# Router logits and second-block layer-norm statistics before the MoE: PSUM bank assignment and ordering across ScalarE, TensorE and VectorE

A Trainium2 kernel in raw Bass, reviewed for correctness before it was run.

## The reference

~~~python
import jax, jax.numpy as jnp
from jax import lax
import numpy as np
D_MODEL = 1024
BATCH = 1
SEQ = 256
DEPTH = 2
N_A_LAYERS = DEPTH // 2
N_B_LAYERS = DEPTH - N_A_LAYERS
N_DENSE = (DEPTH + 1) // 2
N_MOE = DEPTH // 2
DN_HEADS = 8
DN_DK = 128
DN_DV = 128
DN_CONV = 4
DN_CHUNK = 64
SW_Q_HEADS = 16
SW_KV_HEADS = 4
SW_HEAD_DIM = 64
SW_WINDOW = 128
SW_BLOCK = 128
D_FF = 2816
N_EXPERTS = 8
TOP_K = 2
D_EXPERT = 2816
DEEP_ALPHA = (2 * DEPTH) ** 0.25
DEEP_BETA = (8 * DEPTH) ** -0.25
LN_EPS = 1e-5
RMS_EPS = 1e-6
kernel_name = "yoco_deltanet_swa_sink_alibi_moe_deepnorm"
def layer_norm(x, g, b):
    xf = x.astype(jnp.float32)
    mu = jnp.mean(xf, axis=-1, keepdims=True)
    xc = xf - mu
    var = jnp.mean(xc * xc, axis=-1, keepdims=True)
    y = xc * lax.rsqrt(var + LN_EPS) * g.astype(jnp.float32) + b.astype(jnp.float32)
    return y.astype(x.dtype)
def l2_normalize(a):
    return a * lax.rsqrt(jnp.sum(a * a, axis=-1, keepdims=True) + RMS_EPS)
def causal_short_conv(x, w):
    K = w.shape[0]
    T = x.shape[1]
    xp = jnp.pad(x, ((0, 0), (K - 1, 0), (0, 0)))
    return sum(xp[:, i:i + T] * w[i] for i in range(K))
def gated_delta_chunked(q, k, v, g, beta):
    B_, T, H, dk = q.shape
    dv = v.shape[-1]
    C = DN_CHUNK
    N = T // C
    def chunks(a):
        a = a.reshape((B_, N, C, H) + a.shape[3:])
        return jnp.moveaxis(a, 3, 1)
    q, k, v, g, beta = chunks(q), chunks(k), chunks(v), chunks(g), chunks(beta)
    G = jnp.cumsum(g, axis=-1)
    idx = jnp.arange(C)
    incl = idx[:, None] >= idx[None, :]
    strict = idx[:, None] > idx[None, :]
    decay = jnp.exp(jnp.where(incl, G[..., :, None] - G[..., None, :], -jnp.inf))
    kb = k * beta[..., None]
    vb = v * beta[..., None]
    L = jnp.where(strict, jnp.einsum('bhncd,bhnsd->bhncs', kb, k) * decay, 0.0)
    eye = jnp.eye(C, dtype=q.dtype)
    rhs = jnp.concatenate([vb, kb * jnp.exp(G)[..., None]], axis=-1)
    sol = lax.linalg.triangular_solve(eye + L, rhs, left_side=True, lower=True,
                                      unit_diagonal=True)
    U = sol[..., :dv]
    W = sol[..., dv:]
    Aqk = jnp.einsum('bhncd,bhnsd->bhncs', q, k) * decay
    qg = q * jnp.exp(G)[..., None]
    kdec = k * jnp.exp(G[..., -1:] - G)[..., None]
    glast = jnp.exp(G[..., -1])
    xs = tuple(jnp.moveaxis(a, 2, 0) for a in (U, W, qg, Aqk, kdec, glast))
    def step(S, inp):
        u, w, qc, aqk, kd, gl = inp
        v_new = u - jnp.einsum('bhck,bhkv->bhcv', w, S)
        o = jnp.einsum('bhck,bhkv->bhcv', qc, S) + jnp.einsum('bhcs,bhsv->bhcv', aqk, v_new)
        S = S * gl[..., None, None] + jnp.einsum('bhck,bhcv->bhkv', kd, v_new)
        return S, o
    S0 = jnp.zeros((B_, H, dk, dv), q.dtype)
    _, o = lax.scan(step, S0, xs)
    return o.transpose(1, 0, 3, 2, 4).reshape(B_, T, H, dv)
def deltanet_mixer(x, w_in, conv_w, a_log, dt_bias, norm_w, w_out):
    B_, T, _ = x.shape
    H, dk, dv = DN_HEADS, DN_DK, DN_DV
    proj = x @ w_in
    n_qkv = 2 * H * dk + H * dv
    qkv = proj[..., :n_qkv]
    z = proj[..., n_qkv:n_qkv + H * dv]
    b_logit = proj[..., n_qkv + H * dv:n_qkv + H * dv + H]
    a_logit = proj[..., n_qkv + H * dv + H:]
    qkv = jax.nn.silu(causal_short_conv(qkv, conv_w)).astype(jnp.float32)
    q = qkv[..., :H * dk].reshape(B_, T, H, dk)
    k = qkv[..., H * dk:2 * H * dk].reshape(B_, T, H, dk)
    v = qkv[..., 2 * H * dk:].reshape(B_, T, H, dv)
    q = l2_normalize(q) * (dk ** -0.5)
    k = l2_normalize(k)
    beta = jax.nn.sigmoid(b_logit.astype(jnp.float32))
    g = -jnp.exp(a_log.astype(jnp.float32)) * jax.nn.softplus(
        a_logit.astype(jnp.float32) + dt_bias.astype(jnp.float32))
    o = gated_delta_chunked(q, k, v, g, beta)
    o = o * lax.rsqrt(jnp.mean(o * o, axis=-1, keepdims=True) + RMS_EPS) * norm_w.astype(jnp.float32)
    o = o * jax.nn.silu(z.reshape(B_, T, H, dv).astype(jnp.float32))
    return o.reshape(B_, T, H * dv).astype(x.dtype) @ w_out
def shared_kv(x, w_kv):
    B_, T, _ = x.shape
    kv = x @ w_kv
    n = SW_KV_HEADS * SW_HEAD_DIM
    k = kv[..., :n].reshape(B_, T, SW_KV_HEADS, SW_HEAD_DIM)
    v = kv[..., n:].reshape(B_, T, SW_KV_HEADS, SW_HEAD_DIM)
    return k, v
def alibi_slopes(n):
    return 2.0 ** (-8.0 * jnp.arange(1, n + 1, dtype=jnp.float32) / n)
def sliding_window_mixer(x, k_sh, v_sh, w_q, sinks, w_out):
    B_, T, _ = x.shape
    Hq, Hk, hd = SW_Q_HEADS, SW_KV_HEADS, SW_HEAD_DIM
    G = Hq // Hk
    W = SW_BLOCK
    nb = T // W
    q = (x @ w_q).astype(jnp.float32).reshape(B_, nb, W, Hk, G, hd) * (hd ** -0.5)
    def band(a):
        a = a.astype(jnp.float32)
        ap = jnp.pad(a, ((0, 0), (W, 0), (0, 0), (0, 0)))
        prev = ap[:, :T].reshape(B_, nb, W, Hk, hd)
        cur = a.reshape(B_, nb, W, Hk, hd)
        return jnp.concatenate([prev, cur], axis=2)
    kb, vb = band(k_sh), band(v_sh)
    s = jnp.einsum('bnqkgd,bnskd->bnkgqs', q, kb)
    qi = jnp.arange(W)
    sj = jnp.arange(2 * W)
    dist = qi[:, None] + W - sj[None, :]
    kpos = jnp.arange(nb)[:, None] * W - W + sj[None, :]
    valid = ((dist >= 0) & (dist < SW_WINDOW))[None] & (kpos >= 0)[:, None, :]
    slopes = alibi_slopes(Hq).reshape(Hk, G)
    s = s - slopes[:, :, None, None] * dist.astype(jnp.float32)
    s = jnp.where(valid[None, :, None, None], s, -jnp.inf)
    sink = sinks.astype(jnp.float32).reshape(Hk, G)[:, :, None, None]
    m = jnp.maximum(jnp.max(s, axis=-1, keepdims=True), sink)
    p = jnp.exp(s - m)
    p = p / (jnp.sum(p, axis=-1, keepdims=True) + jnp.exp(sink - m))
    o = jnp.einsum('bnkgqs,bnskd->bnqkgd', p, vb).reshape(B_, T, Hq * hd)
    return o.astype(x.dtype) @ w_out
def dense_swiglu(x, w_gu, w_down):
    h = x @ w_gu
    gate, up = h[..., :D_FF], h[..., D_FF:]
    return (jax.nn.silu(gate) * up) @ w_down
def moe_swiglu(x, w_router, w_gu, w_down):
    B_, T, D = x.shape
    xt = x.reshape(-1, D)
    logits = (xt @ w_router).astype(jnp.float32)
    top_v, top_i = lax.top_k(logits, TOP_K)
    top_w = jax.nn.softmax(top_v, axis=-1)
    gates = jnp.sum(jax.nn.one_hot(top_i, N_EXPERTS, dtype=jnp.float32) * top_w[..., None], axis=1)
    out = jnp.zeros_like(xt)
    for e in range(N_EXPERTS):
        h = xt @ w_gu[e]
        y = (jax.nn.silu(h[:, :D_EXPERT]) * h[:, D_EXPERT:]) @ w_down[e]
        out = out + gates[:, e:e + 1].astype(xt.dtype) * y
    return out.reshape(B_, T, D)
def setup_inputs(seed: int = 0) -> dict:
    key = jax.random.key(seed)
    ks = jax.random.split(key, 20)
    f32 = jnp.float32
    D = D_MODEL
    def nrm(k, shape, scale):
        return jax.random.normal(k, shape, f32) * scale
    dn_in_width = 2 * DN_HEADS * DN_DK + 2 * DN_HEADS * DN_DV + 2 * DN_HEADS
    dt = jnp.exp(jax.random.uniform(ks[3], (N_A_LAYERS, DN_HEADS), f32,
                                    math_log(1e-3), math_log(1e-1)))
    dt_bias = dt + jnp.log(-jnp.expm1(-dt))
    n_kv = SW_KV_HEADS * SW_HEAD_DIM
    w_k = nrm(ks[7], (D, n_kv), D ** -0.5)
    w_v = nrm(ks[8], (D, n_kv), D ** -0.5 * DEEP_BETA)
    return {
        "x": jax.random.normal(ks[0], (BATCH, SEQ, D), f32),
        "dn_w_in": nrm(ks[1], (N_A_LAYERS, D, dn_in_width), D ** -0.5),
        "dn_conv_w": nrm(ks[2], (N_A_LAYERS, DN_CONV, 2 * DN_HEADS * DN_DK + DN_HEADS * DN_DV), DN_CONV ** -0.5),
        "dn_a_log": jnp.log(jax.random.uniform(ks[4], (N_A_LAYERS, DN_HEADS), f32, 1.0, 16.0)),
        "dn_dt_bias": dt_bias,
        "dn_norm_w": 1.0 + nrm(ks[5], (N_A_LAYERS, DN_DV), 0.02),
        "dn_w_out": nrm(ks[6], (N_A_LAYERS, DN_HEADS * DN_DV, D), (DN_HEADS * DN_DV) ** -0.5 * DEEP_BETA),
        "w_kv_shared": jnp.concatenate([w_k, w_v], axis=1),
        "sw_w_q": nrm(ks[9], (N_B_LAYERS, D, SW_Q_HEADS * SW_HEAD_DIM), D ** -0.5),
        "sw_sinks": nrm(ks[10], (N_B_LAYERS, SW_Q_HEADS), 1.0),
        "sw_w_out": nrm(ks[11], (N_B_LAYERS, SW_Q_HEADS * SW_HEAD_DIM, D), (SW_Q_HEADS * SW_HEAD_DIM) ** -0.5 * DEEP_BETA),
        "ffn_w_gu": nrm(ks[12], (N_DENSE, D, 2 * D_FF), D ** -0.5),
        "ffn_w_down": nrm(ks[13], (N_DENSE, D_FF, D), D_FF ** -0.5 * DEEP_BETA),
        "moe_w_router": nrm(ks[14], (N_MOE, D, N_EXPERTS), D ** -0.5),
        "moe_w_gu": nrm(ks[15], (N_MOE, N_EXPERTS, D, 2 * D_EXPERT), D ** -0.5),
        "moe_w_down": nrm(ks[16], (N_MOE, N_EXPERTS, D_EXPERT, D), D_EXPERT ** -0.5 * DEEP_BETA),
        "ln_g": 1.0 + nrm(ks[17], (DEPTH, 2, D), 0.02),
        "ln_b": nrm(ks[18], (DEPTH, 2, D), 0.02),
    }
def math_log(v):
    return float(np.log(v))
def reference(x, dn_w_in, dn_conv_w, dn_a_log, dn_dt_bias, dn_norm_w, dn_w_out,
              w_kv_shared, sw_w_q, sw_sinks, sw_w_out, ffn_w_gu, ffn_w_down,
              moe_w_router, moe_w_gu, moe_w_down, ln_g, ln_b):
    k_sh, v_sh = None, None
    for layer in range(DEPTH):
        if layer < N_A_LAYERS:
            i = layer
            h = deltanet_mixer(x, dn_w_in[i], dn_conv_w[i], dn_a_log[i], dn_dt_bias[i],
                               dn_norm_w[i], dn_w_out[i])
        else:
            if layer == N_A_LAYERS:
                k_sh, v_sh = shared_kv(x, w_kv_shared)
            i = layer - N_A_LAYERS
            h = sliding_window_mixer(x, k_sh, v_sh, sw_w_q[i], sw_sinks[i], sw_w_out[i])
        x = layer_norm(DEEP_ALPHA * x + h, ln_g[layer, 0], ln_b[layer, 0])
        j = layer // 2
        if layer % 2 == 0:
            h = dense_swiglu(x, ffn_w_gu[j], ffn_w_down[j])
        else:
            h = moe_swiglu(x, moe_w_router[j], moe_w_gu[j], moe_w_down[j])
        x = layer_norm(DEEP_ALPHA * x + h, ln_g[layer, 1], ln_b[layer, 1])
    return x
_drawn_inputs = setup_inputs
def setup_inputs(seed=0):
    import zlib
    import numpy as np
    out = dict(_drawn_inputs(seed))
    spreads = {}
    factors = {'dn_norm_w': 8.0, 'sw_sinks': 4.658}
    for name, (base, spread) in spreads.items():
        noise = np.random.default_rng([zlib.crc32(name.encode()), seed]).standard_normal(out[name].shape)
        drawn = base * np.exp(spread * noise) if base else spread * noise
        out[name] = __import__('jax').numpy.asarray(drawn.astype(out[name].dtype))
    for name, factor in factors.items():
        out[name] = (out[name] * factor).astype(out[name].dtype)
    return out
~~~

## The kernel before

This version failed with a data race:

~~~text
RaceCondition: Single-core race (core 0)
WRITE(ps) without proper synchronization with prior op READ(ps) which is Activation instruction #348, but this WRITE is only synchronized with Activation instructions through #346.
Prior Instruction I-2908 : ACT Activation wait:S[turned]>=17 out=[dt.float32@xTf_set:[[2048, 128], [256, 4], [1, 128]]] in=[dt.float32@ps_set+2048:[[4096, 128], [1, 512]], 0, 1, 0] func=ActivationFunctionType.Copy  update:S[xT_act]++1
Current Instruction I-2912 : ACT Activation wait:S[ln_mean]>=6 out=[dt.float32@ps_set+2048:[[4096, 128], [1, 1024]], dt.float32@lnvr_set+1:[[2, 128], [1, 1]]] in=[dt.float32@x_set+1024:[[2048, 128], [1, 1024]], dt.float32@lnmu32_set+1:[[2, 128], [1, 1]], 0.03125, 0] func=ActivationFunctionType.Square  update:S[ln_square]++1
~~~

Parts that the change does not touch are left out, as marked.

~~~python
from contextlib import ExitStack
import concourse.bass as bass
from concourse import mybir
ALU = mybir.AluOpType
ACT = mybir.ActivationFunctionType
AX = mybir.AxisListType
F32 = mybir.dt.float32
F32R = mybir.dt.float32r
U32 = mybir.dt.uint32
I32 = mybir.dt.int32
P = 128
BIG = 1.0e30
UNIT = 2048
RAW = 6
CUT = 3
AHEAD = 3
def trunk(nc, x_in, w_in, conv_w, a_log, dt_bias, norm_w, w_out, w_kv, w_q, sinks, w_o, w_gu, w_down,
          w_router, moe_gu, moe_down, ln_g, ln_b, out):
    _, T, D = x_in.shape
    NB = T // P
    KD = D // P
    H = a_log.shape[1]
    DK = P
    TAPS = conv_w.shape[1]
    QKV = conv_w.shape[2] // P
    HQ = sinks.shape[1]
    HKV = 4
    GQ = HQ // HKV
    HD = w_kv.shape[1] // (2 * HKV)
    FF = w_down.shape[1]
    FC = FF // 256
    E = w_router.shape[2]
    ALPHA = float(4 ** 0.25)
    assert (T, D, H, FF, E, NB) == (256, 1024, 8, 2816, 8, 2) and HD == 64
    U_QKV = 0
    U_Z = U_QKV + QKV // 2
    U_OUT = U_Z + 4
    U_GU = U_OUT + 4
    U_DOWN = U_GU + 2 * FC
    U_KV = U_DOWN + FC
    U_Q = U_KV + 2
    U_O = U_Q + 4
    U_MOE = U_O + 4
    CHUNKS = FF // 512 + 1
    GU_E = 4 * (CHUNKS - 1) + 2
    PER_E = GU_E + FC
    PER_IT = 2 * PER_E
    TURNS = E // 2
# ... lines 49 to 52 left out
    with ctx:
        def sb(name, shape, dt=F32, where=None):
            return (where or ctx).enter_context(nc.sbuf_tensor(name, shape, dt))
        def sem(name):
            return ctx.enter_context(nc.semaphore(name))
# ... lines 58 to 69 left out
        lnmu = sb("lnmu", [P, NB])
        lnmu32 = sb("lnmu32", [P, NB])
        lnve = sb("lnve", [P, NB])
        lnrs = sb("lnrs", [P, NB])
        ps = ctx.enter_context(nc.psum_tensor("ps", [P, 8, 512], F32))
        with ExitStack() as a:
            Dm = sb("Dm", [P, NB * H, P], where=a)
            DT = sb("DT", [P, NB * H, P], where=a)
# ... lines 78 to 99 left out
            G = sb("G", [P, NB, H], where=a)
# ... lines 101 to 147 left out
        onehT = sb("onehT", [P, NB, P], F32R)
        xTf = sb("xTf", [P, KD, T])
        oneh = sb("oneh", [P, NB, P])
        iota = sb("iota", [P, P])
# ... lines 152 to 163 left out
        tied = sb("tied", [P, NB * E, E])
        lgs = sb("lgs", [P, NB, E])
        rank = sb("rank", [P, NB, E])
        pick = sb("pick", [P, 2, NB, E])
# ... lines 168 to 176 left out
        wgb = sb("wgb", [P, 2, KD, E])
        wsum = sb("wsum", [P, 2, E])
        raw_in = [sem(f"raw_in{i}") for i in range(RAW)]
        hi_ready, lo_ready, unit_used = sem("hi_ready"), sem("lo_ready"), sem("unit_used")
# ... lines 181 to 209 left out
        wg_here, wsum_mm, wsum_here = (sem(n) for n in ("wg_here", "wsum_mm", "wsum_here"))
        xT_act, xT_dve, lg_mm, sel_here, w2_here = (sem(n) for n in ("xT_act", "xT_dve", "lg_mm", "sel_here", "w2_here"))
        w2_arg, pos_mm, route_here = (sem(n) for n in ("w2_arg", "pos_mm", "route_here"))
        oneh_here, row_here, xe_clear, dispatched = (sem(n) for n in ("oneh_here", "row_here", "xe_clear", "dispatched"))
# ... lines 214 to 233 left out
        xe = nc.dram_tensor("xe", [E * 2 * P, D], F32).ap()
        ys = nc.dram_tensor("ys", [E * 2 * P + P, D], F32).ap()
        NO_ROW = E * 2 * P
        xe_v = xe.rearrange("(e q s) d -> q e s d", q=2, s=P)
        ys_v = ys[0:NO_ROW, :].rearrange("(e q s) d -> q e s d", q=2, s=P)
        mdown_v = moe_down[0].rearrange("e (u k p) n -> u e p k n", p=P, k=2)
        fin = xTf[:, :, :].rearrange("p (b k) t -> p b (k t)", b=NB)
        block = ctx.enter_context(nc.Block())
        def slot(buf, j):
# ... lines 243 to 246 left out
        def _(sp_):
# ... lines 248 to 304 left out
            store(3)
            full = sp_.value_load(cint[0:1, 0:1], min_val=0, max_val=T)
            with sp_.If(full > P):
                sp_.wait_ge(out_done, 16 * NB)
                experts(1)
# ... lines 310 to 313 left out
        def _(pool):
# ... lines 315 to 401 left out
            link(pool.iota(iota[:, :], [[1, P]], base=1, channel_multiplier=0, allow_small_or_imprecise_dtypes=True))
            link(pool.memset(xTf[:, 0:4, :], 0.0))
            settle()
            zeros = xTf[:, 0:4, :].rearrange("p k t -> p (k t)").unsqueeze(1)
            pool.dma_start(xe.rearrange("(r s) d -> s r d", s=P), zeros.to_broadcast([P, 2 * E, D])).then_inc(xe_clear, 16)
            pool.dma_start(ys_v[1].rearrange("e s d -> s e d"), zeros.to_broadcast([P, E, D])).then_inc(ys_clear, 16)
            pool.dma_start(ys[NO_ROW - 2 * P:NO_ROW - P, :], xTf[:, 0:4, :].rearrange("p k t -> p (k t)")).then_inc(ys_clear, 16)
            pool.dma_start(ys[NO_ROW:NO_ROW + P, :], xTf[:, 0:4, :].rearrange("p k t -> p (k t)")).then_inc(ys_clear, 16)
            link(pool.memset(last_place[:, :], float(P)))
            select(last_place[:, :], ALU.is_ge, 0.0, E - 2, [[-1, E]], 0)
# ... lines 412 to 464 left out
            norm(3)
            full = pool.value_load(cint[0:1, 0:1], min_val=0, max_val=T)
            with pool.If(full > P):
                gathers(1)
                norm(4)
        Q_BANK = (3, 7)
        O_BANK = (6, 7, 2, 3)
        def scan_moves():
            vn = vb[:, 0, :, :], vb[:, 1, :, :]
            Wt = Dm[:, 0:H, :]
            S = Dm[:, H:2 * H, :]
# ... lines 476 to 478 left out
        def _(act):
# ... lines 480 to 492 left out
            def deviation(i, b, bank):
                act.wait_ge(ln_mean, 2 * i + b + 1)
                act.activation(ps[:, bank + 2 * b:bank + 2 * b + 2, :].rearrange("p b n -> p (b n)"), x[:, b, :], ACT.Square,
                               scale=1.0 / 32, bias=lnmu32[:, b:b + 1], accum_out=lnvr[:, b:b + 1]).then_inc(ln_square, 1)
                act.wait_ge(ln_square, 2 * i + b + 1)
                act.activation(lnve[:, b:b + 1], lnvr[:, b:b + 1], ACT.Copy, bias=1e-5).then_inc(ln_var, 1)
# ... lines 499 to 641 left out
            for u in range(FC - 2):
                cut_hi(U_DOWN + u + AHEAD)
            deviation(1, 0, 0)
            cut_hi(U_DOWN + FC - 2 + AHEAD)
            deviation(1, 1, 0)
            turn(3)
            cut_hi(U_DOWN + FC - 1 + AHEAD)
            cut_hi(U_KV + AHEAD)
            used(U_KV)
            for m in range(2):
                copy(kT2[0:64, 2 * m, 0, :], ps[0:64, m, 0:T]).then_inc(kB_act, 1)
                copy(kT2[64:128, 2 * m, 1, :], ps[0:64, m, 0:T]).then_inc(kB_act, 1)
            cut_hi(U_KV + 1 + AHEAD)
            def queries(u):
                used(U_Q + u)
                for m in range(2):
                    copy(qT[:, 2 * u + m, :], ps[:, Q_BANK[u % 2], m * T:(m + 1) * T],
                         scale=float(HD) ** -0.5).then_inc(qB_here, 1)
            def exps(gi):
                st = gi % 2
                act.wait_ge(sc_max, gi + 1)
                for b in range(NB):
                    for i in range(GQ):
                        s = sS[:, gi % 3, i, 0:P] if b == 0 else sS[:, gi % 3, i, P:3 * P]
                        act.activation(s, s, ACT.Exp, bias=nmax[:, st, b, i:i + 1],
                                       accum_out=ssum[:, st, b, i:i + 1])
                act.activation(ske[:, st, :, :], ske[:, st, :, :], ACT.Exp).then_inc(sc_exp, 1)
            def turn_probs(gi):
                for r in range(3):
                    n_ = 3 * gi + r
                    act.wait_ge(pt_mm, n_ + 1)
                    copy(pT[:, 4 * r:4 * r + 4, :], ps[:, 4 + n_ % 2, :].rearrange("p (h q) -> p h q", h=4)).then_inc(pt_taken, 1)
            def attended(gi):
                act.wait_ge(pv_mm, gi + 1)
                copy(oT_hi[:, 2 * gi:2 * gi + 2, :], ps[:, 6, :].rearrange("p (k t) -> p k t", k=2)).then_inc(pv_hi, 1)
            queries(0)
            cut_hi(U_Q + 0 + AHEAD)
            queries(1)
            exps(0)
            cut_hi(U_Q + 1 + AHEAD)
            queries(2)
            turn_probs(0)
            attended(0)
            exps(1)
            cut_hi(U_Q + 2 + AHEAD)
            queries(3)
            cut_hi(U_Q + 3 + AHEAD)
            turn_probs(1)
            attended(1)
            exps(2)
            cut_hi(U_O + 0 + AHEAD)
            exps(3)
            turn_probs(2)
            attended(2)
            turn_probs(3)
            attended(3)
            cut_hi(U_O + 1 + AHEAD)
            deviation(2, 0, 4)
            cut_hi(U_O + 2 + AHEAD)
            def xT_copy(i):
                act.wait_ge(turned, 16 + i + 1)
                copy(xT_part(xTf, i), ps[:, 4 + i, :].rearrange("p (k t) -> p k t", k=4)).then_inc(xT_act, 1)
            xT_copy(0)
            xT_copy(1)
            deviation(2, 1, 2)
            xT_copy(3)
            cut_hi(U_O + 3 + AHEAD)
            def experts(p):
                base = U_MOE + p * E * PER_E
                def round_xg(s):
                    for i in range(2):
                        act.wait_ge(xg_turned, 2 * s + i + 1)
                        copy(xg_hi[:, 4 * i:4 * i + 4, :], ps[:, 6 + i, :].rearrange("p (k s) -> p k s", k=4)).then_inc(xg_hi_here, 1)
                def round_h(s, c):
                    act.wait_ge(ff_turned, CHUNKS * s + c + 1)
                    n_ = 4 if c < CHUNKS - 1 else 2
                    copy(hE_hi[:, 4 * c:4 * c + n_, :], ps[:, 6 + c % 2, 0:n_ * P].rearrange("p (m s) -> p m s", m=n_)).then_inc(h_hi, 1)
                def turn_of(it, last):
                    for b in range(2):
                        s = E * p + b + 2 * it
                        for l in range(PER_E):
                            j = base + PER_E * b + l
                            if not (last and PER_E * b + l + AHEAD >= PER_IT):
                                cut_hi(j + AHEAD, it)
                            if p == 0 and last and b == 0 and l == GU_E + 8:
                                act.wait_ge(dispatched, 32 * NB)
                                copy(x[:, :, :], x[:, :, :], scale=ALPHA).then_inc(x_scaled, 1)
                            if p == 0 and it == 0 and b == 0 and l == 12:
                                act.wait_ge(onehT_mm, 1)
                                copy(onehT[:, :, :], ps[:, 5, 0:NB * P].rearrange("p (b t) -> p b t", b=NB)).then_inc(y_out, 1)
                            if l < GU_E:
                                c, t, a = chunk_unit(l)
                                if c == CHUNKS - 1 and a == 1:
                                    used(j, it)
                                    act.activation(sgE[:, c % 2, 0:256], ps[:, 2 * (c % 2), 0:256], ACT.Silu).then_inc(silu_here, 1)
                                elif c < CHUNKS - 1 and t == 0 and a == 1:
                                    used(j, it)
                                    act.activation(sgE[:, c % 2, :], ps[:, 2 * (c % 2), :], ACT.Silu).then_inc(silu_here, 1)
                                elif c >= 1 and t == 1 and a == 0:
                                    round_h(s, c - 1)
                            elif l == GU_E:
                                round_h(s, CHUNKS - 2)
                            elif l == GU_E + 2:
                                round_h(s, CHUNKS - 1)
                            elif l == GU_E + 5:
                                if not (last and b == 1):
                                    round_xg(s + 1)
                            elif l == PER_E - 1 and not (p == 0 and last and b == 1):
                                act.wait_ge(y_free, s + 1 - p)
                                used(j, it)
                                copy(ysb[:, :], ps[:, 4:6, :].rearrange("p b n -> p (b n)")).then_inc(y_out, 1)
                                act.wait_ge(y_out, s + 3)
                                act.dma_start(ys_v[p][b + 2 * it], ysb[:, :]).then_inc(y_there, 16)
                if p:
                    for l in range(AHEAD):
                        cut_hi(base + l)
                round_xg(E * p)
                if p == 0:
                    act.wait_ge(w2_arg, 1)
                    act.activation(gw[:, :, 1:2], gw[:, :, 0:1], ACT.Exp).then_inc(w2_here, 1)
                if p:
                    with act.Fori(0, TURNS - 1) as it:
                        turn_of(it, False)
                else:
                    for it in range(TURNS - 1):
                        turn_of(it, False)
                turn_of(TURNS - 1, True)
            experts(0)
            act.wait_ge(route_here, 1)
            full = act.value_load(cint[0:1, 0:1], min_val=0, max_val=T)
            for i in range(2):
                if i == 0:
# ... lines 774 to 777 left out
            for b in range(NB):
                deviation(3, b, 4)
            with act.If(full > P):
                experts(1)
                for b in range(NB):
                    deviation(4, b, 4)
        @block.vector
        def _(dve):
# ... lines 786 to 804 left out
            def norm(i, bank, last=None, summed=None, between=None, risen=None):
                def pair(bank, b):
                    return ps[:, bank + 2 * b:bank + 2 * b + 2, :].rearrange("p b n -> p (b n)")
                def mean(b):
                    if bank is not None:
# ... lines 810 to 813 left out
                        step(dve.scalar_tensor_tensor(out=x[:, b, :], in0=x[:, b, :], scalar=ALPHA, in1=pair(bank, b),
                                                      op0=ALU.mult, op1=ALU.add, accum_out=lnsum[:, b:b + 1]))
                    dve.tensor_scalar(lnmu32[:, b:b + 1], lnsum[:, b:b + 1], -1.0 / (32 * D), None, ALU.mult).then_inc(ln_mean, 1)
                    step(dve.tensor_scalar(lnmu[:, b:b + 1], lnsum[:, b:b + 1], 1.0 / D, None, ALU.mult))
                def centre(b):
# ... lines 819 to 1056 left out
            dve.wait_ge(wsum_mm, 1)
            step(dve.tensor_reduce(wsum[:, :, :], ps[:, 2, 0:2 * KD * E].rearrange("p (i k e) -> p i e k", i=2, k=KD), AX.X, ALU.add))
            dve.tensor_scalar(wsum[:, 0, :], wsum[:, 0, :], 32.0, None, ALU.mult).then_inc(wsum_here, 1)
            dve.wait_ge(sink_here, 16)
            dve.wait_ge(consts, 4)
# ... lines 1062 to 1064 left out
                if gi >= 3:
                    dve.wait_ge(pt_mm, 3 * (gi - 2))
                for i in range(GQ):
                    slope = 2.0 ** (-8.0 * (GQ * gi + i + 1) / HQ)
                    dve.scalar_tensor_tensor(out=sS[:, gi % 3, i, 0:P], in0=dist[:, 0:P], scalar=-slope,
                                             in1=ps[:, 0, i * P:(i + 1) * P], op0=ALU.mult, op1=ALU.add)
                    last = dve.scalar_tensor_tensor(out=sS[:, gi % 3, i, P:3 * P], in0=dist[:, P:3 * P], scalar=-slope,
                                                    in1=ps[:, 1 + i // 2, (i % 2) * T:(i % 2) * T + T],
                                                    op0=ALU.mult, op1=ALU.add)
                last.then_inc(sc_bias, 1)
                dve.wait_ge(sc_bias, gi + 1)
                link(dve.tensor_reduce(smax[:, st, 0, :], sS[:, gi % 3, :, 0:P], AX.X, ALU.max))
                step(dve.tensor_reduce(smax[:, st, 1, :], sS[:, gi % 3, :, P:3 * P], AX.X, ALU.max))
                skb = sk[:, GQ * gi:GQ * gi + GQ].unsqueeze(1).to_broadcast([P, NB, GQ])
                step(dve.tensor_tensor(smax[:, st, :, :], smax[:, st, :, :], skb, ALU.max))
                link(dve.tensor_scalar(nmax[:, st, :, :], smax[:, st, :, :], -1.0, None, ALU.mult))
                dve.tensor_tensor(ske[:, st, :, :], skb, smax[:, st, :, :], ALU.subtract).then_inc(sc_max, 1)
            def probs(gi):
                st = gi % 2
                dve.wait_ge(sc_exp, gi + 1)
                step(dve.tensor_tensor(ssum[:, st, :, :], ssum[:, st, :, :], ske[:, st, :, :], ALU.add))
                step(dve.reciprocal(sinv[:, st, :, :], ssum[:, st, :, :]))
                dve.tensor_tensor(sS[:, gi % 3, :, 0:P], sS[:, gi % 3, :, 0:P], over(sinv[:, st, 0, :]), ALU.mult)
                dve.tensor_tensor(sS[:, gi % 3, :, P:3 * P], sS[:, gi % 3, :, P:3 * P], over(sinv[:, st, 1, :], 2 * P),
                                  ALU.mult).then_inc(sc_prob, 1)
            def attended(gi):
                dve.wait_ge(pv_hi, gi + 1)
                s = slice(2 * gi, 2 * gi + 2)
                dve.tensor_tensor(oT_lo[:, s, :], ps[:, 6, :].rearrange("p (k t) -> p k t", k=2),
                                  oT_hi[:, s, :].bitcast(F32), ALU.subtract).then_inc(pv_lo, 1)
            scores(0)
            cut_lo(U_Q + 0 + AHEAD)
            probs(0)
            scores(1)
            attended(0)
            scores(2)
            probs(1)
            cut_lo(U_Q + 1 + AHEAD)
            scores(3)
            attended(1)
            cut_lo(U_Q + 2 + AHEAD)
            probs(2)
            cut_lo(U_Q + 3 + AHEAD)
            cut_lo(U_O + 0 + AHEAD)
            probs(3)
            attended(2)
            attended(3)
            cut_lo(U_O + 1 + AHEAD)
            def turned_sum():
                dve.wait_ge(turned, 19)
                dve.tensor_copy(xT_part(xTf, 2), ps[:, 6, :].rearrange("p (k t) -> p k t", k=4)).then_inc(xT_dve, 1)
                dve.wait_ge(turned, 20)
            norm(2, 0, U_O + 3, risen=turned_sum)
            each = [P, NB, E]
            square = [P, NB * E, E]
            other = lgs[:, :, :].unsqueeze(2).to_broadcast([P, NB, E, E])
            own = lgs[:, :, :].unsqueeze(3).to_broadcast([P, NB, E, E])
            def by_block(t):
                return t.rearrange("p (b e) f -> p b e f", b=NB)
            dve.wait_ge(consts, 3)
            dve.wait_ge(wsum_here, 1)
            dve.wait_ge(lg_mm, 1)
            link(dve.tensor_copy(lgs[:, 0, :], ps[:, 0, 0:E]))
            dve.wait_ge(lg_mm, 2)
            step(dve.scalar_tensor_tensor(out=lgs[:, 1, :], in0=wsum[:, 0, :], scalar=lnmu32[:, 1:2], in1=ps[:, 0, E:2 * E],
                                          op0=ALU.mult, op1=ALU.add))
            step(dve.scalar_tensor_tensor(out=lgs[:, 1, :], in0=lgs[:, 1, :], scalar=lnrs[:, 1:2], in1=wsum[:, 1, :],
                                          op0=ALU.mult, op1=ALU.add))
            link(dve.tensor_tensor(by_block(tied[:, :, :]), other, own, ALU.is_equal))
            link(dve.tensor_tensor(by_block(beaten[:, :, 0:E]), other, own, ALU.is_gt))
            settle()
            step(dve.tensor_tensor(by_block(beaten[:, :, E:2 * E]), by_block(tied[:, :, :]),
                                   before[:, :, :].unsqueeze(1).to_broadcast([P, NB, E, E]), ALU.mult))
            step(dve.tensor_reduce(rank[:, :, :], by_block(beaten[:, :, :]), AX.X, ALU.add))
            dve.tensor_scalar(sel[:, :, :], rank[:, :, :], 2.0, None, ALU.is_lt).then_inc(sel_here, 1)
            dve.wait_ge(sel_here, 1)
            dve.wait_ge(pos_mm, 1)
            step(dve.tensor_tensor(place[:, :, :], ps[:, 5, 0:NB * E].rearrange("p (b e) -> p b e", b=NB), sel[:, :, :], ALU.mult))
            for b in range(NB):
                last = dve.tensor_scalar(oneh[:, b, :], iota[:, :], place[:, b, 0:1], None, ALU.is_equal)
            last.then_inc(oneh_here, 1)
            cut_lo(U_O + 2 + AHEAD)
            def route():
                for i in range(2):
                    link(dve.tensor_scalar(pick[:, i, :, :], rank[:, :, :], float(i), None, ALU.is_equal))
                settle()
                for i in range(2):
                    link(dve.tensor_tensor(top[:, i, :, :], pick[:, i, :, :], lgs[:, :, :], ALU.mult))
                settle()
                for i in range(2):
                    link(dve.tensor_reduce(m12[:, i, :, :], top[:, i, :, :], AX.X, ALU.add))
                settle()
                dve.tensor_tensor(gw[:, :, 0:1], m12[:, 1, :, :], m12[:, 0, :, :], ALU.subtract).then_inc(w2_arg, 1)
                cut_lo(U_O + 3 + AHEAD)
            def route_rows():
                where = rowno[:, 0, :].rearrange("p (b e) -> p b e", b=NB)
                link(dve.tensor_tensor(where, place[:, :, :], first_row[:, :].unsqueeze(1).to_broadcast(each), ALU.add))
                link(dve.tensor_tensor(stored[:, 0, :, :], place[:, :, :], last_place[:, :].unsqueeze(1).to_broadcast(each), ALU.is_le))
                link(dve.tensor_scalar(stored[:, 1, :, :], place[:, :, :], float(P), None, ALU.is_gt))
                dve.wait_ge(pos_mm, 2)
                link(dve.tensor_reduce(cmax[:, :], ps[:, 4, 2 * E:3 * E], AX.X, ALU.max))
                settle()
                dve.sem_inc(y_out, 1)
                link(dve.tensor_tensor(rowno[:, 1:3, :], stored[:, :, :, :].rearrange("p q b e -> p q (b e)"),
                                       rowno[:, 0:1, :].to_broadcast([P, 2, NB * E]), ALU.mult))
                dve.tensor_copy(cint[:, :], cmax[:, :]).then_inc(route_here, 1)
            def route_sums():
                settle()
                step(dve.tensor_tensor(prow[:, :, :, :].rearrange("p (q i) b e -> p q i (b e)", i=2),
                                       pick[:, :, :, :].rearrange("p i b e -> p i (b e)").unsqueeze(1).to_broadcast([P, 3, 2, NB * E]),
                                       rowno[:, :, :].unsqueeze(2).to_broadcast([P, 3, 2, NB * E]), ALU.mult))
                step(dve.tensor_reduce(psum_row[:, :, :, :], prow[:, :, :, :], AX.X, ALU.add))
                step(dve.tensor_scalar(psum_row[:, :, :, :], psum_row[:, :, :, :], float(NO_ROW), None, ALU.add))
                dve.tensor_copy(row[:, :, :, :], psum_row[:, :, :, :]).then_inc(row_here, 1)
            def route_last():
                for b in range(NB):
                    last = dve.tensor_scalar(oneh7[:, b, :], iota[:, :], place[:, b, E - 1:E], None, ALU.is_equal)
                last.then_inc(oneh7_here, 1)
            def route_gates():
                dve.wait_ge(w2_here, 1)
                step(dve.tensor_scalar(gw[:, :, 2:3], gw[:, :, 1:2], 1.0, None, ALU.add))
                step(dve.reciprocal(gw[:, :, 2:3], gw[:, :, 2:3]))
                step(dve.tensor_tensor(gw[:, :, 3:4], gw[:, :, 1:2], gw[:, :, 2:3], ALU.mult))
                step(dve.tensor_tensor(gpair[:, :, :], pick[:, :, :, E - 1].rearrange("p i b -> p b i"), gw[:, :, 2:4], ALU.mult))
                link(dve.tensor_reduce(g7[:, :, :], gpair[:, :, :], AX.X, ALU.add))
            route_parts = {3: route_rows, 5: route_sums, 7: route_last, 9: route_gates}
            def experts(p):
                base = U_MOE + p * E * PER_E
                def rest_xg(s):
# ... lines 1194 to 1256 left out
            experts(0)
            full = dve.value_load(cint[0:1, 0:1], min_val=0, max_val=T)
            for i in range(2):
                dve.wait_ge(y_hi_here, i + 1)
# ... lines 1261 to 1275 left out
            norm(3, None, None, whole_sum, lambda: add_spread(4, 1, 1))
            with dve.If(full > P):
                experts(1)
                for b in range(NB):
# ... lines 1280 to 1288 left out
        def _(pe):
# ... lines 1290 to 1475 left out
            W_, S_ = Dm[:, 0:H, :], Dm[:, H:2 * H, :]
# ... lines 1477 to 1554 left out
            def queries(gi):
                if gi == 1:
                    pe.wait_ge(vB_here, 1)
                if gi >= 2:
                    pe.wait_ge(qB_here, 2 * gi - 2)
                to_channels(U_Q + gi, [ps[:, Q_BANK[gi % 2], m * T:(m + 1) * T] for m in range(2)])
            def scores(gi):
                pe.wait_ge(qB_here, 2 * gi + 2)
                if gi:
                    pe.wait_ge(sc_bias, gi)
                for i in range(GQ):
                    q = qT[:, 2 * gi + i // 2, :]
                    k = kT2[:, gi, i % 2, :]
                    mm(ps[:, 0, i * P:(i + 1) * P], q[:, 0:P], k[:, 0:P], True, True)
                    last = mm(ps[:, 1 + i // 2, (i % 2) * T:(i % 2) * T + T], q[:, P:T], k, True, True)
                last.then_inc(sc_mm, 1)
            def attend(gi):
                pe.wait_ge(sc_prob, gi + 1)
                for r in range(3):
                    n_ = 3 * gi + r
                    if n_ >= 2:
                        pe.wait_ge(pt_taken, n_ - 1)
                    for i in range(GQ):
                        last = pe.transpose(ps[:, 4 + n_ % 2, i * P:(i + 1) * P], sS[:, gi % 3, i, r * P:(r + 1) * P],
                                            ident[:, :])
                    last.then_inc(pt_mm, 1)
                pe.wait_ge(pt_taken, 3 * gi + 3)
                if gi:
                    pe.wait_ge(pv_lo, gi)
                v = slice(gi * HD, (gi + 1) * HD)
                for i in range(GQ):
                    o = 64 * (i % 2)
                    c = (i // 2) * T
                    mm(ps[o:o + 64, 6, c:c + P], vB[:, 0, v], pT[:, i, :], True, True)
                    mm(ps[o:o + 64, 6, c + P:c + T], vB[:, 0, v], pT[:, 4 + i, :], True, False)
                    last = mm(ps[o:o + 64, 6, c + P:c + T], vB[:, 1, v], pT[:, 8 + i, :], False, True)
                last.then_inc(pv_mm, 1)
            def project_out(u):
                pe.wait_ge(pv_lo, u + 1)
                to_tokens([U_O + u], 2 * u, 2, u == 0, False, halves(0), oT_hi, oT_lo)
            queries(0)
            pe.wait_ge(kB_act, 4)
            pe.wait_ge(kB_dve, 4)
            pe.wait_ge(consts, 4)
            pe.wait_ge(wsum_here, 1)
            scores(0)
            queries(1)
            scores(1)
            queries(2)
            attend(0)
            scores(2)
            queries(3)
            scores(3)
            attend(1)
            pe.wait_ge(sc_bias, 4)
            pe.wait_ge(qB_here, 8)
            project_out(0)
            project_out(1)
            attend(2)
            attend(3)
            pe.wait_ge(pv_lo, HKV)
            to_tokens([U_O + 2, U_O + 3], 4, 2, False, True, halves(0), oT_hi, oT_lo, True)
            def logits(b, ks, weights):
                for k in ks:
                    last = mm(ps[:, 0, E * b:E * b + E], xTf[:, k, b * P:(b + 1) * P], weights[:, k, :], k == 0, k == KD - 1)
                if KD - 1 in ks:
                    last.then_inc(lg_mm, 1)
            def turn_block(b):
                for i in range(2):
                    for q in range(4):
                        k = 4 * i + q
                        last = pe.transpose(ps[:, 4 + 2 * b + i, q * P:(q + 1) * P], x[:, b, k * P:(k + 1) * P], ident[:, :])
                    last.then_inc(turned, 1)
            def full(n_, bank):
                for _ in range(n_):
                    mm(ps[:, bank, :], oT_hi[:, 0, 0:P], oT_hi[:, 0:2, :].rearrange("p k t -> p (k t)"), True, True)
            pe.wait_ge(ln_done[0], 3)
            turn_block(0)
            pe.wait_ge(wr_here, 48)
            pe.wait_ge(xT_act, 1)
            logits(0, range(2), wr)
            pe.wait_ge(ln_mean, 6)
            turn_block(1)
            logits(0, range(2, 4), wr)
            pe.wait_ge(xT_act, 2)
            logits(0, range(4, 8), wr)
            pe.wait_ge(xT_dve, 1)
            logits(1, range(4), wgb[:, 0, :, :])
            pe.wait_ge(xT_act, 3)
            logits(1, range(4, 8), wgb[:, 0, :, :])
            full(7, 1)
            pe.wait_ge(sel_here, 1)
            mm(ps[:, 5, 0:E], tri_incl[:, :], sel[:, 0, :], True, True)
            mm(ps[:, 5, E:2 * E], tri_incl[:, :], sel[:, 1, :], True, False)
            mm(ps[:, 5, E:2 * E], ones[:, :], sel[:, 0, :], False, True).then_inc(pos_mm, 1)
            for b in range(NB):
                last = mm(ps[:, 4, 2 * E:3 * E], ones[:, :], sel[:, b, :], b == 0, b == 1)
            last.then_inc(pos_mm, 1)
            full(2, 1)
            pe.wait_ge(oneh_here, 1)
            for i in range(2):
                for q in range(4):
                    k = 4 * i + q
                    for b in range(NB):
                        last = mm(ps[:, 6 + i, q * P:(q + 1) * P], x[:, b, k * P:(k + 1) * P], oneh[:, b, :], b == 0, b == 1)
                last.then_inc(xg_turned, 1)
            def experts(p):
                base = U_MOE + p * E * PER_E
                def turn_xg(s):
                    pe.wait_ge(gathered, 16 * s)
                    for i in range(2):
                        for q in range(4):
                            k = 4 * i + q
                            last = pe.transpose(ps[:, 6 + i, q * P:(q + 1) * P], xg[:, k * P:(k + 1) * P], ident[:, :])
                        last.then_inc(xg_turned, 1)
                def turn_h(s, c):
                    pe.wait_ge(act_here, CHUNKS * s + c + 3)
                    pe.wait_ge(h_here, CHUNKS * s + c + 1)
                    for m in range(4 if c < CHUNKS - 1 else 2):
                        last = pe.transpose(ps[:, 6 + c % 2, m * P:(m + 1) * P], actE[:, c % 2, m * P:(m + 1) * P], ident[:, :])
                    last.then_inc(ff_turned, 1)
                def last_unit(w_hi, w_lo):
                    for i in range(2):
                        for kk in range(2):
                            k = 2 * FC - 2 + kk
                            for n_, (h, w) in enumerate(((hE_hi, w_hi), (hE_hi, w_lo), (hE_lo, w_hi))):
                                last = mm(ps[:, 4 + i, :], h[:, k, :], w[:, kk, i * 512:(i + 1) * 512], False, kk == 1 and n_ == 2)
                        last.then_inc(y_half if i == 0 else unit_used, 1)
                def turn_of(it, final):
                    for b in range(2):
                        s = E * p + b + 2 * it
                        for l in range(PER_E):
                            j = base + PER_E * b + l
                            if l < GU_E:
                                c, t, a = chunk_unit(l)
                                if l < 2:
                                    pe.wait_ge(xg_here, 2 * s + a + 1)
                                if t == 0 and a == 0:
                                    pe.wait_ge(act_here, CHUNKS * s + c + 1)
                                ready(j, it)
                                w_hi = slot(hi, j).rearrange("p (k n) -> p k n", k=4)
                                w_lo = slot(lo, j).rearrange("p (k n) -> p k n", k=4)
                                dst = ps[:, 2 * (c % 2) + t, :]
                                for kk in range(4):
                                    k = 4 * a + kk
                                    mm(dst, xg_hi[:, k, :], w_hi[:, kk, :], k == 0, False)
                                    mm(dst, xg_hi[:, k, :], w_lo[:, kk, :], False, False)
                                    last = mm(dst, xg_lo[:, k, :], w_hi[:, kk, :], False, k == KD - 1)
                                last.then_inc(unit_used, 1)
                                if c >= 1 and t == 0 and a == 1:
                                    turn_h(s, c - 1)
                                if p == 0 and it == 0 and b == 0 and l == 11:
                                    pe.wait_ge(oneh7_here, 1)
                                    for bb in range(NB):
                                        last = pe.transpose(ps[:, 5, bb * P:(bb + 1) * P], oneh7[:, bb, :], ident[:, :])
                                    last.then_inc(onehT_mm, 1)
                            else:
                                d = l - GU_E
                                pe.wait_ge(h_here, CHUNKS * s + d // 2 + 3)
                                if d == 0:
                                    pe.wait_ge(y_out, s + 2)
                                ready(j, it)
                                w_hi = slot(hi, j).rearrange("p (k n) -> p k n", k=2)
# ... lines 1718 to 1742 left out
            experts(0)
            full = pe.value_load(cint[0:1, 0:1], min_val=0, max_val=T)
            busy(9, 7)
            for i in range(2):
                pe.wait_ge(y_lo_here, i + 1)
                for b in range(NB):
                    mm(ps[:, 2 * b + i, :], onehT[:, b, :], y_hi[:, i, :], True, False)
                    mm(ps[:, 2 * b + i, :], onehT[:, b, :], y_lo[:, i, :], False, True).then_inc(spread, 1)
            with pe.If(full > P):
                pe.wait_ge(spread_added, 4)
                experts(1)
_INS = ["x", "dn_w_in", "dn_conv_w", "dn_a_log", "dn_dt_bias", "dn_norm_w", "dn_w_out", "w_kv_shared", "sw_w_q",
        "sw_sinks", "sw_w_out", "ffn_w_gu", "ffn_w_down", "moe_w_router", "moe_w_gu", "moe_w_down", "ln_g", "ln_b"]
def kernel(**inputs):
# ... lines 1757 to 1761 left out
    for name in _INS:
        a = np.ascontiguousarray(inputs[name])
        arrays[f"in_{name}"] = a
        args.append(nc.dram_tensor(f"in_{name}", a.shape, mybir.dt.from_np(a.dtype), kind="ExternalInput").ap())
    args.append(nc.dram_tensor("out_0", inputs["x"].shape, F32, kind="ExternalOutput").ap())
# ... lines 1767 to 1769 left out
~~~

## The change

The sliding-window layer's output norm is overlapped with the router. Block 0 is transposed after normalisation, while block 1 is transposed raw and its logits are corrected afterwards with `wsum`, `lnmu32` and `lnrs`. The change makes ScalarE wait for its two block-0 transpose copies before its block-1 variance pass reuses banks 4 and 5 as scratch. It also gives each block's logits a bank of its own (0 and 1) and sends the filler matmuls to bank 6.

~~~diff
--- before.py
+++ after.py
@@ -702,8 +702,9 @@
                 act.wait_ge(turned, 16 + i + 1)
                 copy(xT_part(xTf, i), ps[:, 4 + i, :].rearrange("p (k t) -> p k t", k=4)).then_inc(xT_act, 1)
             xT_copy(0)
             xT_copy(1)
+            act.wait_ge(xT_act, 2)
             deviation(2, 1, 2)
             xT_copy(3)
             cut_hi(U_O + 3 + AHEAD)
             def experts(p):
@@ -1125,9 +1126,9 @@
             dve.wait_ge(wsum_here, 1)
             dve.wait_ge(lg_mm, 1)
             link(dve.tensor_copy(lgs[:, 0, :], ps[:, 0, 0:E]))
             dve.wait_ge(lg_mm, 2)
-            step(dve.scalar_tensor_tensor(out=lgs[:, 1, :], in0=wsum[:, 0, :], scalar=lnmu32[:, 1:2], in1=ps[:, 0, E:2 * E],
+            step(dve.scalar_tensor_tensor(out=lgs[:, 1, :], in0=wsum[:, 0, :], scalar=lnmu32[:, 1:2], in1=ps[:, 1, 0:E],
                                           op0=ALU.mult, op1=ALU.add))
             step(dve.scalar_tensor_tensor(out=lgs[:, 1, :], in0=lgs[:, 1, :], scalar=lnrs[:, 1:2], in1=wsum[:, 1, :],
                                           op0=ALU.mult, op1=ALU.add))
             link(dve.tensor_tensor(by_block(tied[:, :, :]), other, own, ALU.is_equal))
@@ -1615,9 +1616,9 @@
             pe.wait_ge(pv_lo, HKV)
             to_tokens([U_O + 2, U_O + 3], 4, 2, False, True, halves(0), oT_hi, oT_lo, True)
             def logits(b, ks, weights):
                 for k in ks:
-                    last = mm(ps[:, 0, E * b:E * b + E], xTf[:, k, b * P:(b + 1) * P], weights[:, k, :], k == 0, k == KD - 1)
+                    last = mm(ps[:, b, 0:E], xTf[:, k, b * P:(b + 1) * P], weights[:, k, :], k == 0, k == KD - 1)
                 if KD - 1 in ks:
                     last.then_inc(lg_mm, 1)
             def turn_block(b):
                 for i in range(2):
@@ -1641,17 +1642,17 @@
             pe.wait_ge(xT_dve, 1)
             logits(1, range(4), wgb[:, 0, :, :])
             pe.wait_ge(xT_act, 3)
             logits(1, range(4, 8), wgb[:, 0, :, :])
-            full(7, 1)
+            full(7, 6)
             pe.wait_ge(sel_here, 1)
             mm(ps[:, 5, 0:E], tri_incl[:, :], sel[:, 0, :], True, True)
             mm(ps[:, 5, E:2 * E], tri_incl[:, :], sel[:, 1, :], True, False)
             mm(ps[:, 5, E:2 * E], ones[:, :], sel[:, 0, :], False, True).then_inc(pos_mm, 1)
             for b in range(NB):
                 last = mm(ps[:, 4, 2 * E:3 * E], ones[:, :], sel[:, b, :], b == 0, b == 1)
             last.then_inc(pos_mm, 1)
-            full(2, 1)
+            full(2, 6)
             pe.wait_ge(oneh_here, 1)
             for i in range(2):
                 for q in range(4):
                     k = 4 * i + q
~~~

## The check

The check is the build for the chip, then a run in the instruction-level simulator with its race detector on. The run must end, and the outputs must be finite and agree with the reference within bounds. The ways it can end:

A. it passes
B. a data race: two accesses to the same memory (SBUF, PSUM or DRAM) that nothing orders, a PSUM bank conflict among them
C. a semaphore race: a wait that different increments can meet, or an increment or clear that is not ordered with a wait and can change what the wait sees
D. deadlock or hang: instructions wait on each other for ever, whether the build finds the cycle, the simulator stops, or the run times out
E. NaN or inf turns up in an output or on the way
F. wrong values: finite, but they differ from the reference by more than the check allows
G. a read of memory that was never written or still holds another tile's data, or an access out of bounds
H. the build refuses the kernel: no space, an operand or instruction that the hardware rules do not allow, or a check of the builder such as low-precision accumulation
I. the chip stops the program with an error

## The review, before the run

**Banks 4 and 5 (the reported race).** `deviation(2, 1, 2)` computes `bank + 2 * b` = 4, so its Square writes banks 4 and 5.
- The latest earlier users are `turn_block(0)` on TensorE (banks 4 and 5) and `xT_copy(0)`, `xT_copy(1)` on ScalarE (reads of 4 and 5).
- ScalarE waits for the transposes through `turned` 17 and 18.
- Its own reads were not closed before. `act.wait_ge(xT_act, 2)` closes both, because each copy adds one and these are the first two increments in the visible code.
- The next writers are the `pos_mm` matmuls into banks 5 and 4. TensorE has passed `pe.wait_ge(xT_act, 3)` by then, and that increment comes from `xT_copy(3)`, which follows the Square on ScalarE.

**Deadlock from the new wait.** It depends only on the two preceding copies. They need `turn_block(0)`, which needs `ln_done[0]` at 3, and that in turn needs `deviation(2, 0, 4)` earlier on ScalarE. The copies already preceded the deviation, so no new edge runs back. `turn_block(1)` needs `xT_act` 1 and `ln_mean` 6, neither of which depends on `deviation(2, 1, 2)`.

**Banks 0 and 1 (logits).** VectorE's `lgs[:, 0, :]` copy reads bank 0 after `lg_mm` 1, while TensorE goes on to `logits(1, ...)`.
- Those matmuls formerly wrote bank 0 as well. They now write `ps[:, b, 0:E]`, which is bank 1.
- The reader changed with them, to `in1=ps[:, 1, 0:E]`, after `lg_mm` 2.
- The norm's earlier read of banks 0 and 1 is closed by `pe.wait_ge(ln_mean, 6)`.
- The expert matmuls that reuse banks 0 and 1 follow `sel_here`, which VectorE raises after both logit reads.
- Each accumulation group starts at `k == 0`. Transposes issued between its parts go to banks 6 and 7, so they clear no bits of bank 0.

**Bank 6 (fillers).** Its last reader is VectorE's `xTf` part 2 copy, which raises `xT_dve`. TensorE waits for that before `logits(1, range(4), ...)`, hence before `full(7, 6)`.
- ScalarE's `xT_copy(3)` reads bank 7, a different bank.
- `full(2, 6)` is followed on the same engine by the gather matmuls, which start with `b == 0`. ScalarE reads their result only after `xg_turned`.
- The filler width is 2 × 256 = 512 fp32 columns, exactly one bank.

**Counts.** `xT_act` reaches 3 (copies 0, 1, 3), against waits of 1, 2, 3 on TensorE and 2 on ScalarE. `xT_dve` reaches 1. `turned` goes from 16 to 20, against waits of 17 to 20. `lg_mm` reaches 2. `pos_mm` reaches 2. None has a second producer in the visible code.

**`x` and `xTf`.** VectorE waits for `turned` 20 in `turned_sum`, so the raw block-1 `x` is transposed before it is centred. The four `xTf` parts are disjoint, and each is covered by its own wait before the logits read it.

**Numerics.** The block-1 logit is `rs * (x·gw - mu * sum(gw)) + sum(bw)`. The factor 32 on `wsum[:, 0, :]` cancels the 1/32 in `lnmu32`. The bank change does not alter a value.

**Hardware rules.** The VectorE instruction still has one PSUM tensor input, and all PSUM writes are fp32. The Trainium skill's PSUM page forbids two engines in one bank and quadrant at once; no such pair remains in the traced window.

**Least trusted place.** The gather matmuls read normalised `x[:, 1, :]` after `sel_here` and `oneh_here`, with no wait on `ln_done[1]`. This is safe if VectorE makes the last write of the norm, or waits for whoever does; that body is left out. The earlier run also stopped before this point, so the later code was not exercised by it.

Chances: A 0.74, B 0.13, C 0.02, D 0.03, E 0.01, F 0.04, G 0.01, H 0.01, I 0.01.

Forecast: A.

## The result

The version passed the check. It also gave the right result on a Trainium2 chip.

## Why

**Banks 4 and 5.** The earlier run settles the cause. The write at `ps_set+2048` covers 1024 columns, which is banks 4 and 5. It was ordered only after ScalarE instructions through #346, while the copy out of bank 4 was #348.

`act.wait_ge(ln_mean, 6)` orders ScalarE after VectorE, not after ScalarE's own earlier reads. The new `act.wait_ge(xT_act, 2)` does that, since `xT_copy(0)` and `xT_copy(1)` each add one. A wait for 1 would have covered bank 4, the read the tool named, and left the read of bank 5 open (not run).

The wait closes no circle. The increments it needs come earlier in ScalarE's own stream. The copies need `turned` 17 and 18 from `turn_block(0)`. `turn_block(1)` comes after `pe.wait_ge(xT_act, 1)` and `pe.wait_ge(ln_mean, 6)`, and neither needs `deviation(2, 1, 2)`.

**From the Square to the position matmuls.** TensorE next writes banks 5 and 4 with the `pos_mm` matmuls, after `pe.wait_ge(xT_act, 3)`. The third increment comes from `xT_copy(3)`. Between the Square and that copy stands `act.wait_ge(ln_square, 2 * i + b + 1)`, here 6, so the Square has finished before the copy is issued.

**Banks 0 and 1.** After `lg_mm` 1 VectorE copies block 0's logits from bank 0 while TensorE may already run `logits(1, ...)`. Formerly both were in bank 0, at different columns. The Trainium skill's PSUM page says that two engines in one bank and quadrant collide even at disjoint columns. `ps[:, b, 0:E]` now puts the writer in bank 1.

The reader moved along, to `in1=ps[:, 1, 0:E]`, after `lg_mm` 2. Had it stayed at `ps[:, 0, E:2 * E]`, it would have read columns that the router no longer writes (not run).

The first router matmuls write bank 0 before `pe.wait_ge(ln_mean, 6)`. What clears the way in the printed code for the norm's read in `mean(0)` is `pe.wait_ge(xT_act, 1)`: the copy it counts follows `act.wait_ge(ln_mean, 2 * i + b + 1)`, here 5, in `deviation(2, 0, 4)`. `pe.wait_ge(ln_done[0], 3)` does so earlier, and for the whole of block 0's norm, if, as its name suggests, it is raised after block 0's norm; that line is left out. In `mean(0)` the norm reads banks 0 and 1 for block 0 through `pair(bank, b)`, ahead of the `ln_mean` increment that block 0's variance needs. Bank 1 is first written by `logits(1, ...)`, later still.

**Fillers.** `full(7, 1)` directly followed `logits(1, ...)`. With the logits in bank 1, nothing would have kept it from overwriting them before or while VectorE read them (not run), so it had to move. Bank 6 is free by then: its reader is the VectorE copy of part 2, and TensorE passed `pe.wait_ge(xT_dve, 1)` before `logits(1, range(4), ...)`.

After `full(2, 6)` the gather matmuls restart bank 6 with `b == 0`. ScalarE's next read of that bank waits for `xg_turned`.

**Accumulation.** Block 0's group is interrupted by `turn_block(1)`, whose transposes write banks 6 and 7. They cannot clear the bits of bank 0.

**Not settled.** The failed run shows only the first race. Whether the new wait alone would have passed, or whether the detector would next have reported bank 0, was not run. The order of the gather matmuls after block 1's normalisation rests on parts of `norm` that are left out; the pass shows only that it held. Whether the branch `full > P` was taken is not shown.

## On a chip

A simulator pass leaves open how closely the engines meet in a PSUM bank on hardware; the Trainium skill's PSUM page says that a collision is not arbitrated and that reads near the edge of the overlap can be wrong even without an error. Here the version also gave the right result on a Trainium2 chip, which covers the timings that occurred, while the argument for other timings rests on the waits in the code.

## The review in hindsight

The forecast was right. The deciding steps were counting `xT_act` to 2 before the Square, and following the logits, their reader and the fillers each into its new bank.

One reason was weaker than the code allows. "The norm's earlier read of banks 0 and 1 is closed by `pe.wait_ge(ln_mean, 6)`" does not hold for bank 0: `logits(0, range(2), wr)` stands before that wait. The waits that can order it are those ahead of it, `pe.wait_ge(ln_done[0], 3)` and `pe.wait_ge(xT_act, 1)`, and the `ln_mean` wait concerns block 1, whose sums are in banks 2 and 3.

## What to carry to other kernels

When an engine reuses a PSUM bank as scratch, check its own earlier reads and writes of that bank as well as those of other engines; program order on ScalarE did not satisfy the race detector here. Count the wait so that it covers every bank of the write, not only the one the report names. When a result moves to another bank, list everything that writes or reads either bank in that window, filler matmuls included, move writer and reader together, and check that whatever else uses the new bank is moved away or ordered by a wait.
